# A change to a kernel

A Trainium2 kernel in Tile. Each change is traced through the code before it is run; then its result is given, and at the end why.

## The inputs

From the reference program:

~~~python
D_MODEL = 1024
BATCH = 1
SEQ = 1024
DEPTH = 2
N_HEADS = 16
N_KV_HEADS = 2
HEAD_DIM = 64
GROUP = N_HEADS // N_KV_HEADS
ROT_DIM = HEAD_DIM // 4
ROPE_THETA = 500000.0
WINDOW = 128
BLOCK = 128
CONV_CH = D_MODEL // 2
CONV_WIDTH = 31
D_FF = -(-(8 * D_MODEL) // (3 * 256)) * 256
EPS = 1e-6
Q_W = N_HEADS * HEAD_DIM
KV_W = N_KV_HEADS * HEAD_DIM
IN_W = Q_W + 2 * KV_W + 2 * CONV_CH + 2 * D_MODEL
SPLITS = tuple(int(s) for s in np.cumsum([Q_W, KV_W, KV_W, CONV_CH, CONV_CH, D_MODEL])[:])
kernel_name = "hybrid_swa_sink_conformer_gated"
_drawn_inputs = setup_inputs
def setup_inputs(seed: int = 0) -> dict:
    key = jax.random.key(seed)
    ks = jax.random.split(key, 16)
    f32 = jnp.float32
    def nrm(k, shape, scale):
        return jax.random.normal(k, shape, f32) * scale
    return {
        "x": nrm(ks[0], (BATCH, SEQ, D_MODEL), 1.0),
        "norm_mix": 1.0 + nrm(ks[1], (DEPTH, D_MODEL), 0.02),
        "w_in": nrm(ks[2], (DEPTH, D_MODEL, IN_W), D_MODEL ** -0.5),
        "q_norm": 1.0 + nrm(ks[3], (DEPTH, HEAD_DIM), 0.02),
        "k_norm": 1.0 + nrm(ks[4], (DEPTH, HEAD_DIM), 0.02),
        "sinks": nrm(ks[5], (DEPTH, N_HEADS), 0.5),
        "conv_w": nrm(ks[6], (DEPTH, CONV_WIDTH, CONV_CH), CONV_WIDTH ** -0.5),
        "conv_b": nrm(ks[7], (DEPTH, CONV_CH), 0.02),
        "conv_ln_g": 1.0 + nrm(ks[8], (DEPTH, CONV_CH), 0.02),
        "conv_ln_b": nrm(ks[9], (DEPTH, CONV_CH), 0.02),
        "w_conv_out": nrm(ks[10], (DEPTH, CONV_CH, D_MODEL), CONV_CH ** -0.5),
        "w_out": nrm(ks[11], (DEPTH, D_MODEL, D_MODEL), D_MODEL ** -0.5),
        "norm_ffn": 1.0 + nrm(ks[12], (DEPTH, D_MODEL), 0.02),
        "w_gate_up": nrm(ks[13], (DEPTH, D_MODEL, 2 * D_FF), D_MODEL ** -0.5),
        "w_down": nrm(ks[14], (DEPTH, D_FF, D_MODEL), D_FF ** -0.5),
    }
def setup_inputs(seed=0):
    import zlib
    import numpy as np
    out = dict(_drawn_inputs(seed))
    spreads = {}
    factors = {'norm_mix': 4.544,
     'q_norm': 8.0,
     'k_norm': 8.0,
     'sinks': 28.707,
     'conv_b': 3.132,
     'conv_ln_g': 5.149,
     'conv_ln_b': 5.727,
     'norm_ffn': 2.893}
    for name, (base, spread) in spreads.items():
        noise = np.random.default_rng([zlib.crc32(name.encode()), seed]).standard_normal(out[name].shape)
        drawn = base * np.exp(spread * noise) if base else spread * noise
        out[name] = __import__('jax').numpy.asarray(drawn.astype(out[name].dtype))
    for name, factor in factors.items():
        out[name] = (out[name] * factor).astype(out[name].dtype)
    return out
~~~

## The kernel

This version passes the check below. Parts that the changes do not touch are left out, as marked.

~~~python
import heapq
import itertools
from contextlib import ExitStack
import numpy as np
import concourse.bass as bass
import concourse.tile as tile
from concourse import mybir
from concourse.masks import make_identity
from concourse._compat import with_exitstack
F32 = mybir.dt.float32
F32R = mybir.dt.float32r
U32 = mybir.dt.uint32
AF = mybir.ActivationFunctionType
ALU = mybir.AluOpType
AX = mybir.AxisListType
PSUM = bass.MemoryType.PSUM
DRAM = bass.MemoryType.DRAM
P = 128
T = 1024
D = 1024
DEPTH = 2
KD = D // P
NB = T // P
HD = 64
NH = 16
CC = 4
CW = 31
DFF = 2816
NF = DFF // P
EPS = 1e-6
NEG = -1.0e30
HALF = 512
V_GM = 0
V_GF = 8
V_GQ = 16
V_GK = 17
V_CB = 18
V_LG = 22
V_LB = 26
V_CWT = 30
V_SK = V_CWT + CC * CW
NV = V_SK + NH
W_Q, W_K, W_V, W_U, W_UG, W_GA, W_GB = 0, 8, 9, 10, 14, 18, 26
@with_exitstack
def trunk(ctx, tc, xT, win, wcv, wout, wgu, wdn, vecs, cosT, sinT, outT):
    nc = tc.nc
    def pool(name, bufs=1, space=None, stack=None):
        kw = dict(name=name, bufs=bufs, reuse_waits="tile")
        if space is not None:
            kw["space"] = space
        if space is DRAM:
            kw.pop("reuse_waits")
        return (stack or ctx).enter_context(tc.tile_pool(**kw))
    cst = pool("cst")
    hlp = pool("hl")
    wp = pool("w")
    tp = pool("t")
    sm = pool("sm", 2)
    dp = pool("dp", 1, DRAM)
    psm = pool("psm", 1, PSUM)
    order = ctx.enter_context(tc.manual_schedule(engines=MAN))
    ident = cst.tile([P, P], F32, name="ident")
    make_identity(nc, ident)
    onesD = cst.tile([P, 1], F32, name="onesD")
    nc.gpsimd.memset(onesD, 1.0 / D)
    onesC = cst.tile([P, 1], F32, name="onesC")
    nc.gpsimd.memset(onesC, 1.0 / HALF)
    onesmat = cst.tile([P, P], F32, name="onesmat")
    nc.gpsimd.memset(onesmat, 1.0)
    meanmat = cst.tile([P, P], F32, name="meanmat")
    nc.gpsimd.memset(meanmat, 1.0 / HALF)
    blk1 = cst.tile([P, 2], F32, name="blk1")
    nc.gpsimd.memset(blk1, 0.0)
    nc.gpsimd.memset(blk1[0:HD, 0:1], 1.0)
    nc.gpsimd.memset(blk1[HD:P, 1:2], 1.0)
    mprev = cst.tile([P, P], F32, name="mprev")
    nc.gpsimd.memset(mprev, 1.0)
    nc.gpsimd.affine_select(out=mprev, in_=mprev, pattern=[[1, P]], compare_op=ALU.is_gt,
                            fill=0.0, base=0, channel_multiplier=-1)
    mneg = cst.tile([P, P], F32, name="mneg")
    nc.gpsimd.memset(mneg, 0.0)
    nc.gpsimd.affine_select(out=mneg, in_=mneg, pattern=[[-1, P]], compare_op=ALU.is_ge,
                            fill=NEG, base=0, channel_multiplier=1)
    mhalf = cst.tile([P, 16], F32, name="mhalf")
    nc.gpsimd.memset(mhalf, -0.5)
    vec = []
    for l in range(DEPTH):
        v = cst.tile([P, NV], F32, name=f"vec{l}")
        if l == 0:
            nc.scalar.dma_start(v, vecs[l])
        vec.append(v)
    ct = cst.tile([P, T], F32, name="ct")
    st_ = cst.tile([P, T], F32, name="st_")
    wseq = []
    wends = []
    for l in range(DEPTH):
        for j in INPROJ:
            wseq.append((win[l, j], KD * P))
        for i in range(8):
            wseq.append((wcv[l, i], CC * P))
        for e in range(KD):
            wseq.append((wout[l, e], KD * P))
        for group in FGROUPS:
            for f in group:
                wseq.append((wgu[l, f], KD * P))
                wseq.append((wgu[l, NF + f], KD * P))
            prev = FGROUPS[FGROUPS.index(group) - 1] if group[0] else ()
            for f in prev:
                wseq.append((wdn[l, f], D))
        for f in FGROUPS[-1]:
            wseq.append((wdn[l, f], D))
        wends.append(len(wseq))
    raws, ready, given = [], [], [0, 0, 0]
    extra = []
    def fetch(limit=len(wseq)):
        while given[2] < limit and given[2] <= given[0] + (AHEAD2 if extra else AHEAD) + 1:
            src, n = wseq[given[2]]
            raw = wp.tile([P, n], F32, tag="raw", bufs=WRAW, name="raw")
            nc.sync.dma_start(raw, src)
            raws.append(raw)
            given[2] += 1
        while given[1] < given[2] and given[1] <= given[0] + (AHEAD2 if extra else AHEAD):
            n = wseq[given[1]][1]
            raw = raws.pop(0)
            more = extra and given[1] < extra[1] and given[1] % 2
            if more:
                wh = extra[0].tile([P, n], F32R, tag="wh2", bufs=2, name="wh2")
                wl = extra[0].tile([P, n], F32R, tag="wl2", bufs=2, name="wl2")
            else:
                wh = wp.tile([P, n], F32R, tag="wh", bufs=WHI, name="wh")
                wl = wp.tile([P, n], F32R, tag="wl", bufs=WLO, name="wl")
            nc.scalar.copy(wh, raw)
            nc.gpsimd.tensor_tensor(out=wl, in0=raw, in1=wh.bitcast(F32), op=ALU.subtract)
            ready.append((wh, wl))
            given[1] += 1
    def next_w():
        fetch()
        given[0] += 1
        return ready.pop(0)
    clock = [0]
    events = []
    serial = itertools.count()
    def at(when, fn):
        heapq.heappush(events, (when, next(serial), fn))
    def after(n, fn):
        at(clock[0] + n, fn)
    busy = set()
    turn = [0]
    def when_free(bank, n, fn):
        def go():
            if bank in busy:
                after(0.25, go)
            else:
                fn()
        after(n, go)
    def tick():
        clock[0] += 1
        while events and events[0][0] <= clock[0]:
            heapq.heappop(events)[2]()
    def flush():
        while events:
            heapq.heappop(events)[2]()
    def mm3(ps, w, wc, x, first, last):
        wh, wl = w
        xh, xl = x
        for j, (a, b) in enumerate(((wh, xh), (wh, xl), (wl, xh))):
            for n in range(2):
                sl = slice(n * HALF, (n + 1) * HALF)
                nc.tensor.matmul(ps[:, sl], a[:, wc], b[:, sl],
                                 start=first and j == 0, stop=last and j == 2)
    def pstile(wide=False):
        turn[0] = (turn[0] + 1) % 3 if wide else 0
        if wide and turn[0] == 2:
            return psm.tile([P, 4, 2 * P], F32, tag="S", bufs=1, name="ps").rearrange("p a b -> p (a b)")
        return psm.tile([P, T], F32, tag="ps", bufs=2, name="ps")
    def ps_pT(name):
        return psm.tile([P, HALF], F32, tag="pT", bufs=1, name=name)
    def ps_o(name):
        return psm.tile([P, HALF], F32, tag="po", bufs=1, name=name)
    def dense(xs, wide=False):
        w = next_w()
        ps = pstile(wide)
        n = len(xs)
        for k in range(n):
            mm3(ps, w, slice(k * P, (k + 1) * P), xs[k], k == 0, k == n - 1)
            if k < n - 1:
                tick()
        return ps
    def t4(name):
        return tp.tile([P, T], F32, tag="t4", bufs=T4, name=name)
    def pair(tag_i):
        h = hlp.tile([P, T], F32R, tag="hl", bufs=16, name=f"h{tag_i}")
        l_ = hlp.tile([P, T], F32R, tag="hl", bufs=16, name=f"l{tag_i}")
        return h, l_
    def split_plain(x, i):
        h, l_ = pair(i)
        nc.scalar.copy(h, x)
        nc.vector.tensor_tensor(out=l_, in0=x, in1=h.bitcast(F32), op=ALU.subtract)
        return h, l_
    def split_g(x, g, i):
        h, l_ = pair(i)
        nc.scalar.activation(h, x, AF.Copy, scale=g)
        nc.vector.scalar_tensor_tensor(out=l_, in0=x, scalar=g, in1=h.bitcast(F32),
                                       op0=ALU.mult, op1=ALU.subtract)
        return h, l_
    def sumsq(acc, x, e, first=False, add=None):
        sq = acc if e == 0 else t4("sq")
        if first:
            nc.gpsimd.tensor_tensor(out=sq, in0=x, in1=x, op=ALU.mult)
        else:
            nc.scalar.activation(sq, x, AF.Square)
        if e > 0:
            (add or nc.gpsimd).tensor_tensor(out=acc, in0=acc, in1=sq, op=ALU.add)
    def tokmean(pss, acc, ones):
        for b in range(NB):
            nc.tensor.matmul(pss[:, b:b + 1], acc[:, b * P:(b + 1) * P], ones, start=True, stop=True)
        return pss[:, 0:NB]
    def rsqrt_eps(pss, out):
        tmp = sm.tile([P, NB], F32, tag="rse", name="rse")
        nc.vector.tensor_scalar(out=tmp, in0=pss, scalar1=1.0, scalar2=EPS, op0=ALU.mult, op1=ALU.add)
        nc.gpsimd.tensor_tensor(out=out, in0=tmp, in1=mhalf[:, 0:NB], op=ALU.pow)
        return tmp
    def diag(r):
        dg = t4("dg")
        nc.vector.tensor_tensor(out=dg.rearrange("p (b c) -> p b c", b=NB),
                                in0=ident.unsqueeze(1).broadcast_to([P, NB, P]),
                                in1=r.unsqueeze(2).broadcast_to([P, NB, P]), op=ALU.mult)
        return dg
    def bcast_half(pb, dg, out, n):
        sl = slice(n * HALF, (n + 1) * HALF)
        nc.tensor.matmul(pb, onesmat, dg[:, sl], start=True, stop=True)
        nc.scalar.copy(out[:, sl], pb)
    xsp = None
    for l in range(DEPTH):
        vl = vec[l]
        def V(c, n=1):
            return vl[:, c:c + n]
        acc = t4("acc")
        xs = []
        if l == 0:
            ins = ExitStack()
            ip = pool("ip", 1, None, ins)
            xin = [ip.tile([P, T], F32, name=f"xi{e}") for e in range(KD)]
            with tc.manual_schedule(engines={mybir.EngineType.SP}):
                fetch(1)
                for e in range(KD):
                    nc.sync.dma_start(xin[e], xT[e])
                    if e == 0:
                        fetch(2)
                nc.sync.dma_start(vec[1], vecs[1])
                nc.sync.dma_start(ct, cosT)
                nc.sync.dma_start(st_, sinT)
        for e in range(KD):
            x = xin[e] if l == 0 else xacc[e]
            if l > 0:
                nc.sync.dma_start(xsp[e], x)
            xs.append(split_g(x, V(V_GM + e), f"x{e}"))
            sumsq(acc, x, e, l == 0, nc.vector if l == 0 else None)
        if l == 0:
            ins.close()
        if l > 0:
            extra.clear()
            ffn.close()
        mix = ExitStack()
        mp = pool("mp", 1, None, mix)
        e64 = mp.tile([P, NB], F32, name="e64")
        R = mp.tile([P, T], F32, name="R")
        lsum = mp.tile([P, T], F32, name="lsum")
        yd = [dp.tile([P, T], F32, name=f"yd{l}_{c}") for c in range(CC)]
        zd = [dp.tile([P, T], F32, name=f"zd{l}_{c}") for c in range(CC)]
        mA = [dp.tile([P, T], F32, name=f"mA{l}_{i}") for i in range(8)]
        sB = [dp.tile([P, T], F32, name=f"sB{l}_{i}") for i in range(8)]
        att = ExitStack()
        ap_ = pool("ap", 1, None, att)
        rot = ap_.tile([P, T], F32, name="rot")
        nc.gpsimd.memset(rot, 0.0)
        def norm_a():
            rtok = sm.tile([P, NB], F32, tag="rtok", name="rtok")
            msx = rsqrt_eps(tokmean(ps_o("pss"), acc, onesD), rtok)
            nc.vector.tensor_scalar(out=e64, in0=msx, scalar1=HD * EPS, scalar2=None, op0=ALU.mult)
            dg = diag(rtok)
            [when_free('pT', 3 + 2 * n, lambda n=n: bcast_half(ps_pT("pb"), dg, R, n)) for n in range(2)]
        def inproj():
            return dense(xs)
        def rope(src):
            for h in range(2):
                o = h * HD
                nc.sync.dma_start(rot[o:o + 8], src[o + 8:o + 16])
                nc.sync.dma_start(rot[o + 8:o + 16], src[o:o + 8])
            nc.gpsimd.tensor_tensor(out=src, in0=src, in1=ct, op=ALU.mult)
            nc.gpsimd.tensor_tensor(out=rot, in0=rot, in1=st_, op=ALU.mult)
        def headnorm(sq, f):
            pss = ps_o("pssh")
            for b in range(NB):
                nc.tensor.matmul(pss[:, 2 * b:2 * b + 2], sq[:, b * P:(b + 1) * P], blk1,
                                 start=True, stop=True)
            ssb = sm.tile([P, NB, 2], F32, tag="ssb", name="ssb")
            nc.vector.tensor_tensor(out=ssb, in0=pss[:, 0:16].rearrange("p (b h) -> p b h", h=2),
                                    in1=e64.unsqueeze(2).broadcast_to([P, NB, 2]), op=ALU.add)
            nc.gpsimd.tensor_tensor(out=f, in0=ssb.rearrange("p b h -> p (b h)"), in1=mhalf, op=ALU.pow)
            return ssb
        def rope_add(src):
            nc.vector.tensor_tensor(out=src, in0=src, in1=rot, op=ALU.add)
        kh = [ap_.tile([P, T], F32R, name=f"kh{h}") for h in range(2)]
        kl = [ap_.tile([P, T], F32R, name=f"kl{h}") for h in range(2)]
        vv = ap_.tile([P, NB, 2, P], F32R, name="vv")
        def keys(ps):
# ... lines 308 to 312 left out
            f8 = sm.tile([P, 16], F32, tag="f8", name="f8")
            def norm():
                fk = sm.tile([P, 16], F32, tag="fk", name="fk")
                headnorm(sq, fk)
                nc.vector.tensor_scalar(out=f8, in0=fk, scalar1=8.0, scalar2=None, op0=ALU.mult)
# ... lines 318 to 331 left out
            def back(g, kdv, h):
                pk = ps_o("pk")
                for b in range(4):
                    nc.tensor.transpose(pk[:, b * P:(b + 1) * P], kdv[:, 2 * b + h, :], ident)
                sl = slice(g * HALF, (g + 1) * HALF)
                nc.scalar.copy(kh[h][:, sl], pk)
                nc.vector.tensor_tensor(out=kl[h][:, sl], in0=pk, in1=kh[h][:, sl].bitcast(F32),
                                        op=ALU.subtract)
# ... lines 340 to 346 left out
            def turn(g):
                pt = ps_pT("ptv")
                for b in range(4):
                    bb = 4 * g + b
                    nc.tensor.transpose(pt[:, b * P:(b + 1) * P], v32[:, bb * P:(bb + 1) * P], ident)
                ptv = pt.rearrange("p (b h d) -> p b h d", b=4, h=2)
                vs = vv[:, 4 * g:4 * g + 4]
                for h in range(2):
                    nc.scalar.copy(vs[:, :, h, 0:HD], ptv[:, :, h, :])
                    nc.vector.tensor_tensor(out=vs[:, :, h, HD:P], in0=ptv[:, :, h, :],
                                            in1=vs[:, :, h, 0:HD].bitcast(F32), op=ALU.subtract)
# ... lines 358 to 361 left out
        def conv_u(c, ps):
            ur = t4("ur")
            nc.vector.tensor_tensor(out=ur, in0=ps, in1=R, op=ALU.mult)
            held_u[c] = ur
        def conv_g(c, ps):
            ug = t4("ug")
            nc.vector.tensor_tensor(out=ug, in0=ps, in1=R, op=ALU.mult)
            nc.scalar.activation(ug, ug, AF.Sigmoid)
            a = ap_.tile([P, T + CW - 1], F32, tag="a", bufs=2, name="a")
            nc.gpsimd.memset(a[:, 0:CW - 1], 0.0)
            nc.gpsimd.tensor_tensor(out=a[:, CW - 1:], in0=held_u.pop(c), in1=ug, op=ALU.mult)
            after(6, lambda: avals.update({c: a}))
        def conv_taps():
            for c in range(CC):
# ... lines 376 to 379 left out
                y = ap_.tile([P, T], F32, tag="y", bufs=1, name="y")
# ... lines 381 to 397 left out
        def tap(when):
            if next(taps):
                conv_done[0] += 1
                when += TS
            else:
                when += 0.5
            if conv_done[0] < CC * CW:
                at(when, lambda: tap(when))
            else:
                when_free('pT', LN1, ln_mean)
        def ln_mean():
            ys = {}
            def load(c):
                ys[c] = ap_.tile([P, T], F32, tag="a", bufs=2, name="y")
                nc.sync.dma_start(ys[c], yd[c])
            def mean(n):
                sl = slice(n * HALF, (n + 1) * HALF)
                pb = ps_pT("pmu")
                nc.tensor.matmul(pb, meanmat, lsum[:, sl], start=True, stop=True)
                nc.scalar.copy(lsum[:, sl], pb)
            def center(c):
                y = ys[c]
                nc.vector.tensor_tensor(out=y, in0=y, in1=lsum, op=ALU.subtract)
                sq = s2 if c == 0 else t4("sq")
                nc.scalar.activation(sq, y, AF.Square)
                nc.sync.dma_start(yd[c], y)
                if c > 0:
                    after(2, lambda: nc.vector.tensor_tensor(out=s2, in0=s2, in1=sq, op=ALU.add))
                if c < 2:
                    load(c + 2)
            def var():
                rln = sm.tile([P, NB], F32, tag="rln", name="rln")
                rsqrt_eps(tokmean(ps_o("pssl"), s2, onesC), rln)
                load(0)
                load(1)
                def spread():
                    dg = diag(rln)
                    for n in range(2):
                        when_free('pT', 1.5 + 2 * n, lambda n=n: bcast_half(ps_pT("pb"), dg, lsum, n))
# ... lines 437 to 439 left out
            def out(c):
                y = ys[c]
                nc.vector.tensor_tensor(out=y, in0=y, in1=lsum, op=ALU.mult)
                nc.scalar.activation(y, y, AF.Silu, bias=V(V_LB + c), scale=V(V_LG + c))
                nc.sync.dma_start(zd[c], y)
                if c < 2:
                    load(c + 2)
            s2 = ap_.tile([P, T], F32, tag="y", bufs=1, name="s2")
# ... lines 448 to 455 left out
        def queries(i, ps):
# ... lines 457 to 461 left out
            fq = sm.tile([P, 16], F32, tag="fq", bufs=3, name="fq")
            nfq = sm.tile([P, 16], F32, tag="nfq", bufs=3, name="nfq")
            sr = sm.tile([P, NB, 2], F32, tag="sr", bufs=3, name="sr")
            qs = [ap_.tile([P, T], F32R, tag="qs", bufs=QSB, name=f"qs{h}") for h in range(2)]
            def norm():
                ssb = headnorm(sq, fq)
                def finish():
                    nc.vector.tensor_scalar(out=nfq, in0=fq, scalar1=-1.0, scalar2=None, op0=ALU.mult)
                    nc.vector.tensor_tensor(out=sr.rearrange("p b h -> p (b h)"),
                                            in0=ssb.rearrange("p b h -> p (b h)"), in1=fq, op=ALU.mult)
                    nc.vector.tensor_tensor(
                        out=sr, in0=sr,
                        in1=V(V_SK + 2 * i, 2).unsqueeze(1).broadcast_to([P, NB, 2]), op=ALU.mult)
                after(5, finish)
            def split():
                rope_add(q32)
                for h in range(2):
                    hi = slice(h * HD, (h + 1) * HD)
                    lo = slice((1 - h) * HD, (2 - h) * HD)
                    nc.scalar.copy(qs[h][hi], q32[hi])
                for h in range(2):
                    hi = slice(h * HD, (h + 1) * HD)
                    lo = slice((1 - h) * HD, (2 - h) * HD)
                    after(1.5 + h, lambda hi=hi, lo=lo, h=h: nc.vector.tensor_tensor(
                        out=qs[h][lo], in0=q32[hi], in1=qs[h][hi].bitcast(F32), op=ALU.subtract))
# ... lines 487 to 490 left out
        def unit_s(i, j):
            fq, nfq, sr, qs = qready[i]
            hk = i // 4
            if j == 0:
                Av[i] = ap_.tile([P, T], F32, tag="A", bufs=AB, name="A")
            S = psm.tile([P, 4, 2 * P], F32, tag="S", bufs=1, name="S")
# ... lines 497 to 503 left out
            sc = ap_.tile([P, 4, P + 1], F32, tag="sc", bufs=SCB, name="sc")
# ... lines 505 to 507 left out
            den = sm.tile([P, 4], F32, tag="den", bufs=3, name="den")
            def top():
# ... lines 510 to 515 left out
                mx = sm.tile([P, 4], F32, tag="mx", name="mx")
                nc.vector.tensor_reduce(out=mx, in_=sc, axis=AX.X, op=ALU.max)
                nm = sm.tile([P, 4], F32, tag="nm", name="nm")
# ... lines 519 to 522 left out
            def norm():
                ri = sm.tile([P, 4], F32, tag="ri", name="ri")
                nc.vector.reciprocal(ri, den)
                for n in range(4):
                    nc.scalar.activation(sc[:, n, 0:P], sc[:, n, 0:P], AF.Copy, scale=ri[:, n:n + 1])
# ... lines 528 to 530 left out
        def unit_t(i, j, sc):
            busy.add('pT')
            pt = ps_pT("pT").rearrange("p (n q) -> p n q", n=4)
            for n in range(4):
                nc.tensor.transpose(pt[:, n], sc[:, n, 0:P], ident)
            ph = ap_.tile([P, 4, P], F32R, tag="ph", bufs=1, name="ph")
            nc.scalar.copy(ph, pt)
            pl = ap_.tile([P, 4, P], F32R, tag="pl", bufs=1, name="pl")
            after(0.6, lambda: masks(i, j, pt, ph, pl))
        def masks(i, j, pt, ph, pl):
            nc.vector.tensor_tensor(out=pl, in0=pt, in1=ph.bitcast(F32), op=ALU.subtract)
            busy.remove('pT')
            own = []
            for k, src in enumerate((ph, pl)):
                mo = ap_.tile([P, 4, P], F32R, tag=f"mo{k}", bufs=1, name="mo")
                nc.gpsimd.affine_select(out=mo, in_=src.bitcast(F32), pattern=[[0, 4], [1, P]],
                                        compare_op=ALU.is_ge, fill=0.0, base=0, channel_multiplier=-1)
                own.append(mo)
                nc.gpsimd.affine_select(out=src, in_=src.bitcast(F32), pattern=[[0, 4], [-1, P]],
                                        compare_op=ALU.is_gt, fill=0.0, base=0, channel_multiplier=1)
            when_free('po', AD - 0.6, lambda: unit_o(i, j, own, (ph, pl)))
        def unit_o(i, j, own, prv):
            hk = i // 4
            A = Av[i]
# ... lines 555 to 566 left out
            sh = sm.tile([P, 2, P], F32, tag="sh", bufs=1, name="sh")
            nc.scalar.copy(sh[0:HD], pov[HD:P, :, 0, :])
            nc.scalar.copy(sh[HD:P], pov[0:HD, :, 1, :])
            av = A[:, 2 * j * P:(2 * j + 2) * P].rearrange("p (b q) -> p b q", b=2)
            def add():
                for h in range(2):
                    hs = slice(h * HD, (h + 1) * HD)
                    nc.vector.tensor_tensor(out=av[hs], in0=pov[hs, :, h, :], in1=sh[hs], op=ALU.add)
                busy.remove('po')
                done_o.add((i, j))
            after(1.2, add)
        gheld = {}
        def gate(ps):
            g = t4("g")
            nc.vector.tensor_tensor(out=g, in0=ps, in1=R, op=ALU.mult)
            nc.scalar.activation(g, g, AF.Sigmoid)
            return g
        done_o = set()
        def mul_a(i):
            if (i, 3) not in done_o:
                after(1, lambda: mul_a(i))
                return
            g = gheld.pop(i)
            nc.gpsimd.tensor_tensor(out=g, in0=g, in1=Av.pop(i), op=ALU.mult)
            nc.sync.dma_start(mA[i], g)
        wk, wv = next_w(), next_w()
        psk = pstile()
        psv = psm.tile([P, 4, 2 * P], F32, tag="S", bufs=1, name="psv").rearrange("p a b -> p (a b)")
# ... lines 595 to 617 left out
        for idx, j in enumerate(INPROJ[2:-TAIL]):
# ... lines 619 to 623 left out
            if idx == 2:
                start = clock[0] + S0
                for n in range(32):
                    at(start + SP * n, lambda n=n: unit_s(n // 4, n % 4))
            tick()
        while events:
            tick()
        assert conv_done[0] == CC * CW
        dve.close()
        att.close()
        zp_s = ExitStack()
        zp = pool("zp", 1, None, zp_s)
        zs = []
        for c in range(CC):
            z = zp.tile([P, T], F32, tag="z", bufs=4, name="z")
            nc.sync.dma_start(z, zd[c])
            zh = zp.tile([P, T], F32R, name=f"zh{c}")
            nc.scalar.copy(zh, z)
            zl = zp.tile([P, T], F32R, name=f"zl{c}")
            nc.vector.tensor_tensor(out=zl, in0=z, in1=zh.bitcast(F32), op=ALU.subtract)
            zs.append((zh, zl))
        for j in INPROJ[-TAIL:]:
            project(j)
            tick()
        ms = []
        for i in range(8):
            ga = zp.tile([P, T], F32, tag="ga", bufs=3, name="ga")
            nc.sync.dma_start(ga, mA[i])
            gb = zp.tile([P, T], F32, tag="gb", bufs=3, name="gb")
            nc.sync.dma_start(gb, sB[i])
            ps = dense(zs, True)
            nc.vector.tensor_tensor(out=gb, in0=ps, in1=gb, op=ALU.mult)
            nc.vector.tensor_tensor(out=gb, in0=gb, in1=ga, op=ALU.add)
            ms.append(split_plain(gb, f"m{i}"))
        zp_s.close()
        mix.close()
        ffn = ExitStack()
        fp = pool("fp", 1, None, ffn)
        extra[:] = [fp, wends[l]]
        xacc = [fp.tile([P, T], F32, name=f"xa{e}") for e in range(KD)]
        for e in range(KD):
            nc.sync.dma_start(xacc[e], xT[e] if l == 0 else xsp[e])
            ps = dense(ms, True)
            nc.vector.tensor_tensor(out=xacc[e], in0=xacc[e], in1=ps, op=ALU.add)
            tick()
        acc = t4("acc")
        xs = []
        for e in range(KD):
            xs.append(split_g(xacc[e], V(V_GF + e), f"f{e}"))
            sumsq(acc, xacc[e], e, False, nc.vector if e == KD - 1 else None)
        R = fp.tile([P, T], F32, name="R")
        def fnorm():
            rtok = sm.tile([P, NB], F32, tag="rtok", name="rtok")
            rsqrt_eps(tokmean(ps_o("pss"), acc, onesD), rtok)
            dg = diag(rtok)
            for n in range(2):
                after(4 + 2 * n, lambda n=n: bcast_half(ps_pT("pb"), dg, R, n))
        after(FN, fnorm)
        def down(group, acts, last=False):
            wds = [next_w() for _ in group]
            n = len(group)
            for e in range(KD):
                we = slice(e * P, (e + 1) * P)
                if last and e == KD - 1:
                    for h in range(2):
                        sl = slice(h * HALF, (h + 1) * HALF)
                        ps = (ps_pT, ps_o)[h]("pl")
                        prods = [(wds[c][i][:, we], acts[c][j][:, sl])
                                 for c in range(n) for i, j in ((0, 0), (0, 1), (1, 0))]
                        for k, (w, x) in enumerate(prods):
                            nc.tensor.matmul(ps, w, x, start=k == 0, stop=k == 3 * n - 1)
                        nc.vector.tensor_tensor(out=xacc[e][:, sl], in0=xacc[e][:, sl], in1=ps, op=ALU.add)
                        nc.sync.dma_start(outT[e][:, sl], xacc[e][:, sl])
                    continue
                ps = pstile(True)
                for c in range(n):
                    mm3(ps, wds[c], we, acts[c], c == 0, c == n - 1)
                nc.vector.tensor_tensor(out=xacc[e], in0=xacc[e], in1=ps, op=ALU.add)
                if last:
                    nc.sync.dma_start(outT[e], xacc[e])
                tick()
        pend = None
        for group in FGROUPS:
            acts = []
            for f in group:
                psg = dense(xs, True)
                tick()
                psu = dense(xs, True)
                tick()
                def evac(psg=psg, psu=psu, acts=acts):
                    g = t4("g")
                    nc.vector.tensor_tensor(out=g, in0=psg, in1=R, op=ALU.mult)
                    nc.scalar.activation(g, g, AF.Silu)
                    u = t4("u")
                    nc.vector.tensor_tensor(out=u, in0=psu, in1=R, op=ALU.mult)
                    nc.gpsimd.tensor_tensor(out=g, in0=g, in1=u, op=ALU.mult)
                    ah = fp.tile([P, T], F32R, tag="ah", bufs=2 * G, name="ah")
                    nc.scalar.copy(ah, g)
                    al = fp.tile([P, T], F32R, tag="al", bufs=2 * G, name="al")
                    nc.vector.tensor_tensor(out=al, in0=g, in1=ah.bitcast(F32), op=ALU.subtract)
                    acts.append((ah, al))
                evac()
            if pend is not None:
                down(*pend)
            pend = (group, acts)
        if l == DEPTH - 1:
            down(*pend, last=True)
            ffn.close()
        else:
            down(*pend)
            xsp = [dp.tile([P, T], F32, name=f"xsp{e}") for e in range(KD)]
G = 2
FGROUPS = [tuple(range(f, min(f + G, NF))) for f in range(0, NF, G)]
# ... lines 737 to 740 left out
INPROJ = [W_K, W_V, _u[0], _ug[0], 0, _u[1], _ug[1], 1, _gb[0], _u[2], 2, _ug[2], _ga[0], 3, _gb[1], _ga[1],
          4, _u[3], _ga[2], 5, _ug[3], _ga[3], 6, _gb[2], _ga[4], 7, _gb[3], _ga[5], _gb[4], _gb[5],
          _ga[6], _ga[7], _gb[6], _gb[7]]
_E = mybir.EngineType
MAN = {_E.PE}
AB = 2
AHEAD = 1
AHEAD2 = 2
TD, AD = 7.5, 5.5
S0 = 16
SP = 6.0
TAIL = 2
T1, T2, SCB = 2.2, 3.5, 2
QSP = 7
TS = 1.42
LN1 = 7
LC = (0, 2, 7, 9)
NA = 2
NV_ = 7
FN = 6
QN = 5
QSB = 4
WRAW, WHI, WLO, T4 = 2, 3, 2, 4
def _tables():
    inv = (500000.0 ** (-np.arange(0, 16, 2) / 16)).astype(np.float32)
    ang = np.arange(T, dtype=np.float32)[:, None] * inv[None, :]
    c = np.cos(ang.astype(np.float64)).astype(np.float32).T
    s = np.sin(ang.astype(np.float64)).astype(np.float32).T
    ct = np.ones((P, T), np.float32)
    st = np.zeros((P, T), np.float32)
    for o in (0, HD):
        ct[o:o + 8] = c
        ct[o + 8:o + 16] = c
        st[o:o + 8] = -s
        st[o + 8:o + 16] = s
    return ct, st
def _tiles(w, k, n):
    L = w.shape[0]
    return np.ascontiguousarray(
        w.reshape(L, k, P, n, P).transpose(0, 3, 2, 1, 4).reshape(L, n, P, k * P))
def _layout(i):
    i = {k: np.asarray(v) for k, v in i.items()}
    vecs = np.zeros((DEPTH, P, NV), np.float32)
    for l in range(DEPTH):
        v = vecs[l]
        v[:, V_GM:V_GM + 8] = i["norm_mix"][l].reshape(8, P).T
        v[:, V_GF:V_GF + 8] = i["norm_ffn"][l].reshape(8, P).T
        v[:, V_GQ] = np.tile(i["q_norm"][l], 2)
        v[:, V_GK] = np.tile(i["k_norm"][l], 2)
# ... lines 790 to 794 left out
    ct, st = _tables()
    return dict(
        xT=np.ascontiguousarray(i["x"][0].T).reshape(KD, P, T),
# ... lines 798 to 800 left out
        wgu=_tiles(i["w_gate_up"], KD, 2 * NF),
        wdn=np.ascontiguousarray(i["w_down"]).reshape(DEPTH, NF, P, D),
        vecs=vecs, cosT=ct, sinT=st,
    )
def kernel(**inputs):
# ... lines 806 to 810 left out
    for name, a in arrays.items():
        args[name] = nc.dram_tensor(name, a.shape, F32, kind="ExternalInput").ap()
    args["outT"] = nc.dram_tensor("outT", (KD, P, T), F32, kind="ExternalOutput").ap()
# ... lines 814 to 818 left out
~~~

## The check

Each version is built for the chip and then run in the instruction-level simulator with its race detector on. The run must end, and the outputs must be finite and agree with the reference within bounds. A version can fail by a data race, a semaphore race, a deadlock, NaN or inf, wrong values, a read of memory that it has not written, or a refusal by the build. The simulator fills memory that was never written with NaN and refuses most reads of bytes that still belong to an earlier tile. Tile gives a tile its slot at its first write; tiles of one tag take their slots in the order in which the code first writes them, while other ready work may be reordered; a deadlock over slots is found when the kernel is built.

## Change 1, to the kernel above

~~~diff
--- before.py
+++ after.py
@@ -44,20 +44,20 @@
 @with_exitstack
 def trunk(ctx, tc, xT, win, wcv, wout, wgu, wdn, vecs, cosT, sinT, outT):
     nc = tc.nc
-    def pool(name, bufs=1, space=None, stack=None):
+    def pool(name, bufs=1, space=None, stack=None, side=None):
         kw = dict(name=name, bufs=bufs, reuse_waits="tile")
+        if side is not None:
+            kw["side"] = side
         if space is not None:
             kw["space"] = space
         if space is DRAM:
             kw.pop("reuse_waits")
         return (stack or ctx).enter_context(tc.tile_pool(**kw))
     cst = pool("cst")
-    hlp = pool("hl")
-    wp = pool("w")
     tp = pool("t")
     sm = pool("sm", 2)
     dp = pool("dp", 1, DRAM)
-    psm = pool("psm", 1, PSUM)
+    hlp = wp = psm = None
     order = ctx.enter_context(tc.manual_schedule(engines=MAN))
     ident = cst.tile([P, P], F32, name="ident")
     make_identity(nc, ident)
@@ -89,8 +89,6 @@
         if l == 0:
             nc.scalar.dma_start(v, vecs[l])
         vec.append(v)
-    ct = cst.tile([P, T], F32, name="ct")
-    st_ = cst.tile([P, T], F32, name="st_")
     wseq = []
     wends = []
     for l in range(DEPTH):
@@ -100,35 +98,22 @@
             wseq.append((wcv[l, i], CC * P))
         for e in range(KD):
             wseq.append((wout[l, e], KD * P))
-        for group in FGROUPS:
-            for f in group:
-                wseq.append((wgu[l, f], KD * P))
-                wseq.append((wgu[l, NF + f], KD * P))
-            prev = FGROUPS[FGROUPS.index(group) - 1] if group[0] else ()
-            for f in prev:
-                wseq.append((wdn[l, f], D))
-        for f in FGROUPS[-1]:
-            wseq.append((wdn[l, f], D))
         wends.append(len(wseq))
     raws, ready, given = [], [], [0, 0, 0]
-    extra = []
+    part = [0]
     def fetch(limit=len(wseq)):
-        while given[2] < limit and given[2] <= given[0] + (AHEAD2 if extra else AHEAD) + 1:
+        limit = min(limit, wends[part[0]])
+        while given[2] < limit and given[2] <= given[0] + AHEAD + 1:
             src, n = wseq[given[2]]
             raw = wp.tile([P, n], F32, tag="raw", bufs=WRAW, name="raw")
             nc.sync.dma_start(raw, src)
             raws.append(raw)
             given[2] += 1
-        while given[1] < given[2] and given[1] <= given[0] + (AHEAD2 if extra else AHEAD):
+        while given[1] < given[2] and given[1] <= given[0] + AHEAD:
             n = wseq[given[1]][1]
             raw = raws.pop(0)
-            more = extra and given[1] < extra[1] and given[1] % 2
-            if more:
-                wh = extra[0].tile([P, n], F32R, tag="wh2", bufs=2, name="wh2")
-                wl = extra[0].tile([P, n], F32R, tag="wl2", bufs=2, name="wl2")
-            else:
-                wh = wp.tile([P, n], F32R, tag="wh", bufs=WHI, name="wh")
-                wl = wp.tile([P, n], F32R, tag="wl", bufs=WLO, name="wl")
+            wh = wp.tile([P, n], F32R, tag="wh", bufs=WHI, name="wh")
+            wl = wp.tile([P, n], F32R, tag="wl", bufs=WLO, name="wl")
             nc.scalar.copy(wh, raw)
             nc.gpsimd.tensor_tensor(out=wl, in0=raw, in1=wh.bitcast(F32), op=ALU.subtract)
             ready.append((wh, wl))
@@ -137,6 +122,57 @@
         fetch()
         given[0] += 1
         return ready.pop(0)
+    fw = None
+    pieces = []
+    def piece(src, n=HALF):
+        hi = fw.tile([P, n], F32R, tag="phi", bufs=NPC, name="phi")
+        nc.scalar.copy(hi, src)
+        lo = fw.tile([P, n], F32R, tag="plo", bufs=NPC, name="plo")
+        nc.gpsimd.tensor_tensor(out=lo, in0=src, in1=hi.bitcast(F32), op=ALU.subtract)
+        return hi, lo
+    def wraw(src, n=KD * P):
+        r = fw.tile([P, n], F32, tag="fraw", bufs=3, name="fraw")
+        nc.sync.dma_start(r, src)
+        return r
+    def fsum():
+        return fw.tile([P, HALF], F32, tag="fs", bufs=4, name="fs")
+    def stream(l):
+        c0, c1 = slice(0, HALF), slice(HALF, 2 * HALF)
+        sub = lambda o, a, b, op=ALU.subtract: nc.vector.tensor_tensor(out=o, in0=a, in1=b, op=op)
+        for f in range(NF):
+            g, u = wraw(wgu[l, f]), wraw(wgu[l, NF + f])
+            if f < NCL:
+                for r in (g, u):
+                    for c in (c0, c1):
+                        yield piece(r[:, c])
+                continue
+            yield piece(g[:, c0])
+            s1, s2 = fsum(), fsum()
+            sub(s1, u[:, c0], u[:, c1], ALU.add)
+            sub(s2, s1, g[:, c0])
+            yield piece(s2)
+            s3 = fsum()
+            sub(s3, g[:, c0], u[:, c0])
+            yield piece(s3)
+            yield piece(s1)
+            yield piece(u[:, c1])
+            yield piece(g[:, c1])
+            s4 = fsum()
+            sub(s4, g[:, c1], s2)
+            yield piece(s4)
+        for eg in range(2):
+            for f in range(NF):
+                r = wraw(wdn[l, f][:, eg * HALF:(eg + 1) * HALF], HALF)
+                yield piece(r)
+    def ahead(n):
+        while len(pieces) < n:
+            p = next(fstream, None)
+            if p is None:
+                return
+            pieces.append(p)
+    def next_p():
+        ahead(PAHEAD)
+        return pieces.pop(0)
     clock = [0]
     events = []
     serial = itertools.count()
@@ -235,9 +271,15 @@
         vl = vec[l]
         def V(c, n=1):
             return vl[:, c:c + n]
-        acc = t4("acc")
-        xs = []
+        psx = ExitStack()
+        psm = pool("psm", 1, PSUM, psx)
+        part[0] = l
         if l == 0:
+            acc = t4("acc")
+            xs = []
+            rgt = ExitStack()
+            wp = pool("w", 1, None, rgt, "right")
+            hlp = pool("hl", 1, None, rgt, "right")
             ins = ExitStack()
             ip = pool("ip", 1, None, ins)
             xin = [ip.tile([P, T], F32, name=f"xi{e}") for e in range(KD)]
@@ -248,21 +290,17 @@
                     if e == 0:
                         fetch(2)
                 nc.sync.dma_start(vec[1], vecs[1])
-                nc.sync.dma_start(ct, cosT)
-                nc.sync.dma_start(st_, sinT)
-        for e in range(KD):
-            x = xin[e] if l == 0 else xacc[e]
-            if l > 0:
-                nc.sync.dma_start(xsp[e], x)
-            xs.append(split_g(x, V(V_GM + e), f"x{e}"))
-            sumsq(acc, x, e, l == 0, nc.vector if l == 0 else None)
-        if l == 0:
+            for e in range(KD):
+                x = xin[e]
+                xs.append(split_g(x, V(V_GM + e), f"x{e}"))
+                sumsq(acc, x, e, True, nc.vector)
             ins.close()
-        if l > 0:
-            extra.clear()
-            ffn.close()
         mix = ExitStack()
         mp = pool("mp", 1, None, mix)
+        ct = mp.tile([P, T], F32, name="ct")
+        st_ = mp.tile([P, T], F32, name="st_")
+        nc.sync.dma_start(ct, cosT)
+        nc.sync.dma_start(st_, sinT)
         e64 = mp.tile([P, NB], F32, name="e64")
         R = mp.tile([P, T], F32, name="R")
         lsum = mp.tile([P, T], F32, name="lsum")
@@ -657,83 +695,205 @@
             ms.append(split_plain(gb, f"m{i}"))
         zp_s.close()
         mix.close()
-        ffn = ExitStack()
-        fp = pool("fp", 1, None, ffn)
-        extra[:] = [fp, wends[l]]
-        xacc = [fp.tile([P, T], F32, name=f"xa{e}") for e in range(KD)]
+        lft = ExitStack()
+        fw = pool("fw", 1, None, lft)
+        fstream = stream(l)
+        xst = ExitStack()
+        xp = pool("xp", 1, None, xst)
+        xacc = [xp.tile([P, T], F32, name=f"xa{e}") for e in range(KD)]
+        xsp = [dp.tile([P, T], F32, name=f"xs{l}_{e}") for e in range(KD)]
+        actd = [dp.tile([P, T], F32, name=f"act{l}_{f}") for f in range(NF)]
         for e in range(KD):
-            nc.sync.dma_start(xacc[e], xT[e] if l == 0 else xsp[e])
+            nc.sync.dma_start(xacc[e], xT[e] if l == 0 else xnx[e])
             ps = dense(ms, True)
+            if e >= KD - 3:
+                ahead(2 * (e - KD + 4))
             nc.vector.tensor_tensor(out=xacc[e], in0=xacc[e], in1=ps, op=ALU.add)
+            nc.sync.dma_start(xsp[e], xacc[e])
             tick()
+        rgt.close()
+        psx.close()
+        rgt = ExitStack()
+        psf = ExitStack()
+        fps = pool("fps", 1, PSUM, psf)
+        def bank(name="b"):
+            return fps.tile([P, HALF], F32, tag="b", bufs=8, name=name)
+        def prod(ps, a, ai, bh, bl, first, last):
+            ah, al = a
+            for j, (w, x) in enumerate(((ah, bh), (ah, bl), (al, bh))):
+                nc.tensor.matmul(ps, w[:, ai * P:(ai + 1) * P], x, start=first and j == 0,
+                                 stop=last and j == 2, skip_group_check=True)
+        def prod4(ps, a, b, first, last):
+            for k in range(4):
+                prod(ps, a, k, b[0][:, k], b[1][:, k], first and k == 0, last and k == 3)
+        bp = pool("bp", 1, None, rgt, "right")
+        B = {}
+        for n in ("11", "21", "22"):
+            B[n] = [bp.tile([P, 4, HALF], F32R, name=f"B{n}{w}") for w in "hl"]
         acc = t4("acc")
-        xs = []
+        b12 = ExitStack()
+        b12p = pool("b12", 1, None, b12, "right")
+        B["12"] = [b12p.tile([P, 4, HALF], F32R, name=f"B12{w}") for w in "hl"]
         for e in range(KD):
-            xs.append(split_g(xacc[e], V(V_GF + e), f"f{e}"))
-            sumsq(acc, xacc[e], e, False, nc.vector if e == KD - 1 else None)
+            x, g = xacc[e], V(V_GF + e)
+            for n in range(2):
+                bh, bl = (t[:, e % 4] for t in B[f"{1 + e // 4}{1 + n}"])
+                sl = slice(n * HALF, (n + 1) * HALF)
+                nc.scalar.activation(bh, x[:, sl], AF.Copy, scale=g)
+                nc.vector.scalar_tensor_tensor(out=bl, in0=x[:, sl], scalar=g, in1=bh.bitcast(F32),
+                                               op0=ALU.mult, op1=ALU.subtract)
+            sumsq(acc, x, e, False, nc.vector if e == KD - 1 else None)
+        xst.close()
+        fst = ExitStack()
+        btp = pool("bt", 1, None, fst)
+        fp = pool("fp", 1, None, fst)
         R = fp.tile([P, T], F32, name="R")
         def fnorm():
             rtok = sm.tile([P, NB], F32, tag="rtok", name="rtok")
-            rsqrt_eps(tokmean(ps_o("pss"), acc, onesD), rtok)
+            rsqrt_eps(tokmean(bank("pss"), acc, onesD), rtok)
             dg = diag(rtok)
             for n in range(2):
-                after(4 + 2 * n, lambda n=n: bcast_half(ps_pT("pb"), dg, R, n))
+                after(4 + 2 * n, lambda n=n: bcast_half(bank("pb"), dg, R, n))
         after(FN, fnorm)
-        def down(group, acts, last=False):
-            wds = [next_w() for _ in group]
-            n = len(group)
-            for e in range(KD):
-                we = slice(e * P, (e + 1) * P)
-                if last and e == KD - 1:
-                    for h in range(2):
-                        sl = slice(h * HALF, (h + 1) * HALF)
-                        ps = (ps_pT, ps_o)[h]("pl")
-                        prods = [(wds[c][i][:, we], acts[c][j][:, sl])
-                                 for c in range(n) for i, j in ((0, 0), (0, 1), (1, 0))]
-                        for k, (w, x) in enumerate(prods):
-                            nc.tensor.matmul(ps, w, x, start=k == 0, stop=k == 3 * n - 1)
-                        nc.vector.tensor_tensor(out=xacc[e][:, sl], in0=xacc[e][:, sl], in1=ps, op=ALU.add)
-                        nc.sync.dma_start(outT[e][:, sl], xacc[e][:, sl])
-                    continue
-                ps = pstile(True)
-                for c in range(n):
-                    mm3(ps, wds[c], we, acts[c], c == 0, c == n - 1)
-                nc.vector.tensor_tensor(out=xacc[e], in0=xacc[e], in1=ps, op=ALU.add)
-                if last:
-                    nc.sync.dma_start(outT[e], xacc[e])
+        def spread(k):
+            y = []
+            for e in (k, k + 4):
+                t = t4("y")
+                nc.sync.dma_start(t, xsp[e])
+                nc.scalar.activation(t, t, AF.Copy, scale=V(V_GF + e))
+                y.append(t)
+            (y11, y12), (y21, y22) = [(t[:, 0:HALF], t[:, HALF:T]) for t in y]
+            t1 = fsum()
+            nc.vector.tensor_tensor(out=t1, in0=y12, in1=y11, op=ALU.subtract)
+            t2 = fsum()
+            nc.vector.tensor_tensor(out=t2, in0=y22, in1=t1, op=ALU.subtract)
+            t3 = fsum()
+            nc.vector.tensor_tensor(out=t3, in0=y22, in1=y12, op=ALU.subtract)
+            t4_ = fsum()
+            nc.vector.tensor_tensor(out=t4_, in0=t2, in1=y21, op=ALU.subtract)
+            for n, t in (("t2", t2), ("t3", t3), ("t1", t1), ("t4", t4_)):
+                bh, bl = (w[:, k] for w in B[n])
+                nc.scalar.copy(bh, t)
+                nc.vector.tensor_tensor(out=bl, in0=t, in1=bh.bitcast(F32), op=ALU.subtract)
+        def finish(f, g, u):
+            nc.scalar.activation(g, g, AF.Silu)
+            nc.gpsimd.tensor_tensor(out=g, in0=g, in1=u, op=ALU.mult)
+            nc.sync.dma_start(actd[f], g)
+        h0, h1 = slice(0, HALF), slice(HALF, T)
+        for f in range(NCL):
+            gu = [t4("g"), t4("u")]
+            for m in range(2):
+                bs = [bank(), bank()]
+                for kk in range(2):
+                    a = next_p()
+                    for k in range(4):
+                        for n in range(2):
+                            bb = B[f"{1 + kk}{1 + n}"]
+                            prod(bs[n], a, k, bb[0][:, k], bb[1][:, k], kk == 0 and k == 0, kk == 1 and k == 3)
+                        tick()
+                for n, sl in enumerate((h0, h1)):
+                    nc.vector.tensor_tensor(out=gu[m][:, sl], in0=bs[n], in1=R[:, sl], op=ALU.mult)
+            finish(f, *gu)
+            if f == 0:
+                for n in ("t1", "t2", "t3", "t4"):
+                    B[n] = [btp.tile([P, 4, HALF], F32R, name=f"B{n}{w}") for w in "hl"]
+                for k in range(4):
+                    spread(k)
+        b12.close()
+        fq = pool("fq", 1, None, fst)
+        def half(name):
+            return fq.tile([P, HALF], F32, tag="c", bufs=4, name=name)
+        for f in range(NCL, NF):
+            g, u = t4("g"), t4("u")
+            b1 = bank()
+            prod4(b1, next_p(), B["11"], True, False)
+            s = half("s")
+            nc.scalar.copy(s, b1)
+            b6 = bank()
+            prod4(b6, next_p(), B["t2"], True, True)
+            u2 = half("u2")
+            nc.vector.tensor_tensor(out=u2, in0=b6, in1=s, op=ALU.add)
+            b7 = bank()
+            prod4(b7, next_p(), B["t3"], True, True)
+            u3 = half("u3")
+            nc.vector.tensor_tensor(out=u3, in0=b7, in1=u2, op=ALU.add)
+            b5 = bank()
+            prod4(b5, next_p(), B["t1"], True, False)
+            nc.vector.tensor_tensor(out=u[:, h1], in0=b5, in1=u3, op=ALU.add)
+            b4 = bank()
+            prod4(b4, next_p(), B["t4"], True, True)
+            nc.vector.tensor_tensor(out=u[:, h0], in0=u3, in1=b4, op=ALU.subtract)
+            nc.vector.tensor_tensor(out=u, in0=u, in1=R, op=ALU.mult)
+            prod4(b1, next_p(), B["21"], False, True)
+            nc.vector.tensor_tensor(out=g[:, h0], in0=b1, in1=R[:, h0], op=ALU.mult)
+            prod4(b5, next_p(), B["22"], False, True)
+            nc.vector.tensor_tensor(out=g[:, h1], in0=b5, in1=u2, op=ALU.add)
+            nc.vector.tensor_tensor(out=g[:, h1], in0=g[:, h1], in1=R[:, h1], op=ALU.mult)
+            finish(f, g, u)
+        fst.close()
+        rgt.close()
+        dst = ExitStack()
+        fa = pool("fa", 1, None, dst)
+        rgt = ExitStack()
+        if l < DEPTH - 1:
+            wp = pool("w", 1, None, rgt, "right")
+            hlp = pool("hl", 1, None, rgt, "right")
+            xnx = [dp.tile([P, T], F32, name=f"xn{e}") for e in range(KD)]
+            xs = []
+            acc = t4("acc")
+        heads = {}
+        def act(f):
+            a = fa.tile([P, T], F32, tag="al", bufs=2, name="al")
+            nc.sync.dma_start(a, actd[f])
+            ah = fa.tile([P, T], F32R, tag="ah", bufs=FL + 1, name="ah")
+            nc.scalar.copy(ah, a)
+            al = fa.tile([P, T], F32R, tag="am", bufs=FL + 1, name="am")
+            nc.vector.tensor_tensor(out=al, in0=a, in1=ah.bitcast(F32), op=ALU.subtract)
+            return ah, al
+        acts = []
+        todo = [(eg, f) for eg in range(2) for f in range(NF)]
+        def more(n):
+            while len(acts) < n and todo:
+                acts.append(act(todo.pop(0)[1]))
+        def done(e, pe):
+            x = t4("x")
+            nc.sync.dma_start(x, xsp[e])
+            for n, sl in enumerate((h0, h1)):
+                nc.vector.tensor_tensor(out=x[:, sl], in0=x[:, sl], in1=pe[n], op=ALU.add)
+                if l == DEPTH - 1:
+                    nc.sync.dma_start(outT[e][:, sl], x[:, sl])
+            if l < DEPTH - 1:
+                nc.sync.dma_start(xnx[e], x)
+                vn = vec[l + 1]
+                xs.append(split_g(x, vn[:, V_GM + e:V_GM + e + 1], f"x{e}"))
+                sumsq(acc, x, e, False, nc.vector if e == KD - 1 else None)
+        for eg in range(2):
+            bs = {(e, n): bank() for e in range(4) for n in range(2)}
+            for f in range(NF - FL):
+                more(2)
+                w, a = next_p(), acts.pop(0)
+                for e in range(4):
+                    for j, (wi, xi) in enumerate(((0, 0), (0, 1), (1, 0))):
+                        for n, sl in enumerate((h0, h1)):
+                            nc.tensor.matmul(bs[e, n], w[wi][:, e * P:(e + 1) * P], a[xi][:, sl],
+                                             start=f == 0 and j == 0, stop=False, skip_group_check=True)
+            more(FL)
+            ws, xa = [next_p() for _ in range(FL)], [acts.pop(0) for _ in range(FL)]
+            for e in range(4):
+                for n, sl in enumerate((h0, h1)):
+                    for i in range(FL):
+                        for j, (wi, xi) in enumerate(((0, 0), (0, 1), (1, 0))):
+                            nc.tensor.matmul(bs[e, n], ws[i][wi][:, e * P:(e + 1) * P], xa[i][xi][:, sl],
+                                             start=False, stop=i == FL - 1 and j == 2, skip_group_check=True)
+                done(4 * eg + e, [bs[e, 0], bs[e, 1]])
                 tick()
-        pend = None
-        for group in FGROUPS:
-            acts = []
-            for f in group:
-                psg = dense(xs, True)
-                tick()
-                psu = dense(xs, True)
-                tick()
-                def evac(psg=psg, psu=psu, acts=acts):
-                    g = t4("g")
-                    nc.vector.tensor_tensor(out=g, in0=psg, in1=R, op=ALU.mult)
-                    nc.scalar.activation(g, g, AF.Silu)
-                    u = t4("u")
-                    nc.vector.tensor_tensor(out=u, in0=psu, in1=R, op=ALU.mult)
-                    nc.gpsimd.tensor_tensor(out=g, in0=g, in1=u, op=ALU.mult)
-                    ah = fp.tile([P, T], F32R, tag="ah", bufs=2 * G, name="ah")
-                    nc.scalar.copy(ah, g)
-                    al = fp.tile([P, T], F32R, tag="al", bufs=2 * G, name="al")
-                    nc.vector.tensor_tensor(out=al, in0=g, in1=ah.bitcast(F32), op=ALU.subtract)
-                    acts.append((ah, al))
-                evac()
-            if pend is not None:
-                down(*pend)
-            pend = (group, acts)
-        if l == DEPTH - 1:
-            down(*pend, last=True)
-            ffn.close()
-        else:
-            down(*pend)
-            xsp = [dp.tile([P, T], F32, name=f"xsp{e}") for e in range(KD)]
-G = 2
-FGROUPS = [tuple(range(f, min(f + G, NF))) for f in range(0, NF, G)]
+        dst.close()
+        lft.close()
+        psf.close()
+NCL = 2
+NPC = 8
+PAHEAD = 6
+FL = 3
 _u = [W_U + c for c in range(CC)]
 _ug = [W_UG + c for c in range(CC)]
 _ga = [W_GA + i for i in range(8)]
@@ -745,7 +905,6 @@
 MAN = {_E.PE}
 AB = 2
 AHEAD = 1
-AHEAD2 = 2
 TD, AD = 7.5, 5.5
 S0 = 16
 SP = 6.0
~~~

### Trace

1. Hunks in order.
 - `pool` gains `side`. `hlp`, `wp` and `psm` start as None, and `ct`/`st_` leave `cst`.
 - `wseq` loses the FFN weights. `extra` becomes `part`, and `fetch` is capped at `wends[part[0]]`.
 - New `piece`/`wraw`/`fsum`/`stream`/`ahead`/`next_p` on pool `fw`: `phi`/`plo` 8 × 2048 B each, `fraw` 3 × 4096 B, `fs` 4 × 2048 B.
 - Layer start: `psm` is opened per layer. At l = 0, `w` and `hl` are opened on the right. `ct`/`st_` go into `mp`.
 - FFN: pools `xp`, `fps` (tag `b`, 8 banks), `bp`, `b12`, `bt`, `fp`, `fq`, `fa`. Two classical tiles (`NCL`), then a seven-product scheme, then a down projection with 8 open banks.
 - Constants: `NCL`, `NPC`, `PAHEAD`, `FL` are added; `G`, `FGROUPS`, `AHEAD2` are removed. `FN = 6` stays.

2. Pool nesting. On the left, `fw`, `xp` open after `mix.close()`; `xst.close()` pops `xp`; `bt`, `fp`, `fq` pop at `fst.close()`; `fa` pops, then `fw`. On the right, `w`, `hl` pop at `rgt.close()`; `bp`, `b12` follow, with `b12.close()` popping the top one. Every close removes the top of its side.

3. Does `fetch` outrun its pool? At layer 0 it stops at `wends[0]`, and `given[0]` reaches `wends[0]` at the eighth `w_out` tile, so `ready` is empty when the first `w` closes. The second `w` is opened before any fetch of layer 1, which needs `part[0] = l`. Nothing remains open here.

4. Space at the peak, when `bt`, `fp`, `bp`, `b12` and `fw` coexist. `cst` is about 4128 B, `t4` 16384 B, and the printed `sm` tags about 2464 B. `fw` is 16384 + 16384 + 12288 + 8192 = 53248 B. `bt` is 8 × 8192 = 65536 B and `R` 4096 B. `bp` + `b12` is 49152 + 16384 = 65536 B. The sum is 211392 B. The Trainium skill's SBUF page gives about 208 KiB usable, about 212,800 B. It fits by about 1,400 B on printed lines; further `sm` or `tp` tags in left-out lines cannot be counted.

5. Is the seven-product algebra right? The pieces come out as g·c0 (A11), s2, s3, s1, u·c1 (A22), g·c1 (A12), s4. The products consume them with B11, t2, t3, t1, t4, B21, B22 in that order. s1 = A21+A22, s2 = s1−A11, s3 = A11−A21, s4 = A12−s2; t1 = B12−B11, t2 = B22−t1, t3 = B22−B12, t4 = t2−B21. Then u[h1] = P5+P7+P6+P1, u[h0] = u3−P4, g[h0] = P1+P2, g[h1] = P5+P3+u2. These are Winograd's formulas, so the values agree.

6. `b1` is read by `nc.scalar.copy(s, b1)` while its group is open, then continued with `first=False`. The PSUM page states that a synchronised read mid-group is allowed, and each tile of tag `b` has its own bank, so no other group's `start` clears its bits.

7. Piece slots. `ahead(6)` then a pop means that before product k, pieces up to k+5 are emitted; slot reuse reaches k−3, whose matmuls are already emitted. In the down tail, three `next_p()` calls emit up to base+7, which reuses base−1. Eight slots are just enough.

8. `fs` is shared by `stream` and `spread`. When `spread` runs after f = 0, four pieces have been popped and 3 + 6 = 9 generated. The ninth is `piece(g[:, c0])` of f = 2, where the generator rests before `s1, s2 = fsum(), fsum()`. No stream sum is live, so the sixteen `spread` sums cycle cleanly through four slots.

9. Who writes the new `R` before its first read? `R = fp.tile([P, T], F32, name="R")` is fresh. Its only writer is `bcast_half(bank("pb"), dg, R, n)`, ending in `nc.scalar.copy(out[:, sl], pb)`. That is queued by `after(4 + 2 * n, ...)` inside `fnorm`, itself queued by `after(FN, fnorm)`. With c the clock at that call, `fnorm` runs at c+6, and the two copies are emitted at c+10 and c+12.

10. The first reader is in the loop at f = 0, m = 0. `tick()` stands inside `for k in range(4)`, under `for kk in range(2)`, so m = 0 gives exactly 8 ticks: c+1 to c+4 for kk = 0, c+5 to c+8 for kk = 1. No tick comes between `after(FN, fnorm)` and this loop: only definitions and the `h0, h1` assignment lie there, and `next_p`/`ahead` do not tick.

11. Events met: at c+6 (kk = 1, k = 1) `fnorm` emits `tokmean`, `rsqrt_eps` and `diag`. At c+8 no copy is due. Then `nc.vector.tensor_tensor(out=gu[m][:, sl], in0=bs[n], in1=R[:, sl], op=ALU.mult)` is emitted for m = 0, both halves. The write of `R[:, h0]` comes two ticks later, in kk = 0 of m = 1, and `R[:, h1]` at c+12.

12. Does something else close it? The old loop ran two `dense` calls, each 7 inner ticks plus one outer, so 16 ticks passed before `evac()` read `R`, after c+12. The new loop evacuates each m after 8. No `flush()` is called, `FN = 6` is unchanged, and the earlier `R` is another tile in closed `mp`. Dependencies follow traced order, so the multiply has no write of `R` to wait for; the later copies can only be ordered behind it.

13. What those bytes hold: `fp` lies on the left in space that earlier pools used and closed. The tile takes its slot only at its first write, and that has not happened. The multiply therefore reads memory that this tile never wrote, on every schedule. The m = 1 read, at c+16, is good.

14. Remaining places. `t4` at f = 0 holds acc, dg, g, u, four slots. In the down phase of layer 0, `acc` is kept and `x`, `sq` cycle through the rest. `xs` takes 16 `hl` slots. `xnx` is written before layer 1 reads it. No further fault appears on printed lines.

15. Weighing: the narrow space sum is only possible trouble, whereas the read of `R` two ticks before its first write is certain and met in layer 0's first gate tile. The forecast is a read of unwritten memory.

Verdict before the run: it reads memory that it has not written, or goes out of bounds (chance of passing: 5 in 100).

### Result

The version read memory that it had not written, or went out of bounds.

~~~text
RuntimeError: Attempt to read data for sbuf tensor R_5613 (id: 744) accessed memory that's potentially conflicting with
  - hm5_4911 (line 228, id: 668)
  - lm5_4912 (line 229, id: 669)
~~~

## Trying a fix

Steps 9 to 13 found this fault: `R_5613` is the FFN `R`, read before its first write, while its bytes still carry `hm5_4911` and `lm5_4912` of the closed `hl`. Both broadcasts must be emitted by tick c+8; `FN = 2` puts them at c+6 and c+8.

~~~diff
--- before.py
+++ after.py
@@ -917,5 +917,5 @@
 NA = 2
 NV_ = 7
-FN = 6
+FN = 2
 QN = 5
 QSB = 4
~~~

`fnorm` now runs at c+2 and the copies at c+6 and c+8. The eighth tick fires its event before the m = 0 multiplies, so both halves are written first. No margin remains, but the clock moves in whole ticks. Tag `b` holds two sums, `pss` and two broadcasts, five of eight banks; `t4` still holds four tiles. The space total is unchanged. The remaining risk is a fault in the seven-product or down phase that this read hid. Chance of passing: 82 in 100.

The patched version passed the check.

The pass confirms that moving `fnorm` four ticks earlier removes the refused read; the patched version was not run on a chip. The patch cures the fault and keeps the whole change, but gives up four ticks between the last `sumsq` and `tokmean`. "Both broadcasts must be emitted by tick c+8" holds only while the multiplies stay put: by count, evacuating `gu` after both m, at c+16, would also put the read behind both copies, and its four sums, `pss` and two broadcasts take seven of the eight banks.

## Why change 1 failed

A dependency follows the traced order, and Tile gives a slot at the first write. In this kernel, whose pools have `reuse_waits="tile"`, a read emitted before its tile's writer therefore has nothing to wait for, neither the write nor the former owner of the bytes. Before the change, the 16 ticks of two `dense` calls put `evac()` behind both copies. A chip would be harmed too: the gate half of f = 0 would be scaled by stale bytes.

The trace in hindsight. The forecast was right. Steps 9 to 12 decided it, and they hold. One label is off: step 4 calls its sum the peak, but with `mp`, `ap`, `w` and `hl` open in the attention phase the printed lines already come to about 211700 B, which still fits. The message adds what step 13 left open: the stale bytes belonged to tiles of the right-hand pool `hl`. The result settles the narrow space doubt of step 4, since a program was built and ran up to the read. That sum left tags in unprinted lines uncounted and said so. The trace named no second fault, and the patched version met none.

To carry over. When a loop that drives clock-queued work is rewritten, recount the ticks between queuing a tile's writer and the first emitted read of that tile; a read emitted earlier has no write to depend on.
